# A change to a kernel

A Trainium2 kernel in raw Bass. Each change is traced through the code before it is run; then its result is given, and at the end why.

## The inputs

From the reference program:

~~~python
D_MODEL = 1024
BATCH = 1
SEQ = 256
DEPTH = 1
DEC_BATCH = 8
DEC_SEQ = 1
PAST_LEN = 2048
PAGE_SIZE = 128
N_META = 16
RET_HEADS = 4
RET_DK = 128
RET_DV = 256
RET_QK = RET_HEADS * RET_DK
RET_V = RET_HEADS * RET_DV
CHUNK = 128
LEAD_PAD = (-N_META) % CHUNK
ROPE_BASE = 10000.0
POOL_WINDOWS = (2, 4, 8, 16)
POOL_GROUPS = 4
POOL_GROUP_DIM = D_MODEL // 8
POOL_WIDTH = POOL_GROUPS * POOL_GROUP_DIM
POOL_BUF = max(POOL_WINDOWS) - 1
N_EXPERTS = 32
TOP_K = 4
D_FF = D_MODEL
SWIGLU_LIMIT = 7.0
SWIGLU_ALPHA = 1.702
MOE_BLOCK = 128
EPS = 1e-6
IN_WIDTHS = (RET_QK, RET_QK, RET_V, RET_V, POOL_WIDTH, D_MODEL, D_MODEL)
IN_TOTAL = sum(IN_WIDTHS)
IN_SPLITS = tuple(int(s) for s in np.cumsum(IN_WIDTHS)[:-1])
kernel_name = "gated_retention_pool_moe_step"
_drawn_inputs = setup_inputs
def setup_inputs(seed: int = 0) -> dict:
    key = jax.random.key(seed)
    ks = jax.random.split(key, 24)
    f32 = jnp.float32
    nrm = lambda k, shape, s: jax.random.normal(k, shape, f32) * s
    return {
        "x_prompt": nrm(ks[0], (BATCH, SEQ, D_MODEL), 1.0),
        "x_sample": nrm(ks[1], (DEC_BATCH, DEC_SEQ, D_MODEL), 1.0),
        "state_ret": nrm(ks[2], (DEPTH, DEC_BATCH, RET_HEADS, RET_DK, RET_DV), 0.5),
        "state_pool": nrm(ks[3], (DEPTH, DEC_BATCH, POOL_BUF, POOL_WIDTH), 1.0),
        "meta_tokens": nrm(ks[4], (N_META, D_MODEL), 1.0),
        "norm_mix": 1.0 + nrm(ks[5], (DEPTH, D_MODEL), 0.05),
        "w_in": nrm(ks[6], (DEPTH, D_MODEL, IN_TOTAL), D_MODEL ** -0.5),
        "ret_gn": 1.0 + nrm(ks[7], (DEPTH, RET_V), 0.05),
        "pool_w": nrm(ks[8], (DEPTH, POOL_GROUPS, POOL_GROUP_DIM, POOL_GROUP_DIM), POOL_GROUP_DIM ** -0.5),
        "pool_scale": 1.0 + nrm(ks[9], (DEPTH, POOL_WIDTH), 0.05),
        "w_ret_branch": nrm(ks[10], (DEPTH, RET_V, D_MODEL), RET_V ** -0.5),
        "w_pool_branch": nrm(ks[11], (DEPTH, POOL_WIDTH, D_MODEL), POOL_WIDTH ** -0.5),
        "w_out": nrm(ks[12], (DEPTH, D_MODEL, D_MODEL), D_MODEL ** -0.5),
        "norm_ffn": 1.0 + nrm(ks[13], (DEPTH, D_MODEL), 0.05),
        "w_router": nrm(ks[14], (DEPTH, D_MODEL, N_EXPERTS), D_MODEL ** -0.5),
        "b_router": nrm(ks[15], (DEPTH, N_EXPERTS), 0.01),
        "w_gate_up": nrm(ks[16], (DEPTH, N_EXPERTS, D_MODEL, 2 * D_FF), D_MODEL ** -0.5),
        "b_gate_up": nrm(ks[17], (DEPTH, N_EXPERTS, 2 * D_FF), 0.02),
        "w_down": nrm(ks[18], (DEPTH, N_EXPERTS, D_FF, D_MODEL), D_FF ** -0.5),
        "b_down": nrm(ks[19], (DEPTH, N_EXPERTS, D_MODEL), 0.02),
        "norm_final": 1.0 + nrm(ks[20], (D_MODEL,), 0.05),
    }
def setup_inputs(seed=0):
    import zlib
    import numpy as np
    out = dict(_drawn_inputs(seed))
    spreads = {}
    factors = {'b_gate_up': 5.648, 'b_down': 6.54}
    for name, (base, spread) in spreads.items():
        noise = np.random.default_rng([zlib.crc32(name.encode()), seed]).standard_normal(out[name].shape)
        drawn = base * np.exp(spread * noise) if base else spread * noise
        out[name] = __import__('jax').numpy.asarray(drawn.astype(out[name].dtype))
    for name, factor in factors.items():
        out[name] = (out[name] * factor).astype(out[name].dtype)
    return out
~~~

## The kernel

This version passes the check below. Parts that the changes do not touch are left out, as marked.

~~~python
from contextlib import ExitStack
import numpy as np
import concourse.bass as bass
from concourse import mybir
F32 = mybir.dt.float32
F32R = mybir.dt.float32r
I32 = mybir.dt.int32
U32 = mybir.dt.uint32
ALU = mybir.AluOpType
ACT = mybir.ActivationFunctionType
AX = mybir.AxisListType
P = 128
D = 1024
KD = D // P
NPR, NS, NM = 256, 8, 16
NT = NPR + NS
NA = NT + NM
H, DK, DV = 4, 128, 256
PG = 4
WINDOWS = (2, 4, 8, 16)
PBUF = 15
NE = 32
TOPK = 4
CAP = 64
NPASS = -(-NT // CAP)
NPAIR = NE // 2
ALPHA, LIMIT = 1.702, 7.0
EPS = 1e-6
PAST = 2048
FAR = 4096.0
SLOT = 2048
RING = 12
STAGE = 2
ORDER = ([(0, "gu", k) for k in range(8)] + [(1, "gu", k) for k in range(2)] + [(0, "dn", k) for k in range(4)]
         + [(1, "gu", k) for k in range(2, 8)] + [(1, "dn", k) for k in range(4)])
NCH = len(ORDER)
def ends_banks(i):
    return ORDER[i][1:] == ("gu", KD - 1)
COUNTED = [i for i in range(NCH) if not ends_banks(i)]
V0, K0, Q0, P0, G0, GA0, GB0 = 0, 8, 12, 16, 20, 28, 36
PROJ = [*range(8, 16), *range(4, 8), *range(0, 4), *range(24, 28), *range(16, 24), *range(28, 36), *range(36, 44)]
N_IN = len(PROJ)
T_POOL, T_YB, T_YA, T_OUT, T_END = 44, 48, 56, 64, 72
AUX_BANKS = {}
AUX_AFTER = {n: [] for n in range(-1, T_END)}
def _aux(after, name, banks):
    AUX_BANKS[name] = banks
    AUX_AFTER[after].append(name)
# ... lines 49 to 66 left out
AUX = [a for n in range(-1, T_END) for a in AUX_AFTER[n]]
AUX_AT = {a: i for i, a in enumerate(AUX)}
def bank_owner(i):
    last = 0
    for j in range(i):
        if set(AUX_BANKS[AUX[j]]) & set(AUX_BANKS[AUX[i]]):
            last = j + 1
    return last
CHUNKS = ([("in", n) for n in range(0, N_IN, 2)] + [("pb", c) for c in range(2)]
          + [("ret", c) for c in range(4)] + [("out", c) for c in range(4)])
MIX_SLOTS = 4
C_PB = N_IN // 2
C_RET, C_OUT = C_PB + 2, C_PB + 6
def last_tile(i):
    kind, c = CHUNKS[i]
    return {"in": c + 1, "pb": T_YB + 4 * c + 3, "ret": T_YA + 2 * c + 1, "out": T_OUT + 2 * c + 1}[kind]
ROOT_AFTER = {21: 0, 23: 1, 35: 2}
CONST = {}
# ... lines 85 to 90 left out
N_CONST = _o + (-_o) % 4
def constants():
    c = np.zeros((P, N_CONST), np.float32)
    def put(name, v):
        o, w = CONST[name]
        c[:, o:o + w] = v
# ... lines 97 to 120 left out
def log_decay():
    return np.log1p(-np.exp2(np.float32(-5.0) - np.arange(H, dtype=np.float32))).astype(np.float32)
CHUNK_DEC = [float(np.exp(np.float32(P) * g)) for g in log_decay()]
STEP_DEC = [float(np.exp(g)) for g in log_decay()]
def build(nc, ins, outs):
# ... lines 126 to 128 left out
    with ExitStack() as ctx:
        def sem(name):
            return ctx.enter_context(nc.semaphore(name))
        mixer_only = ExitStack()
        def sb(name, n, dt=F32, where=ctx):
            return where.enter_context(nc.sbuf_tensor(name, [P, n], dt))
        def msb(name, n):
            return sb(name, n, F32, mixer_only)
        ring = sb("ring", RING * SLOT)
        def slot(s):
            return ring[:, s * SLOT:(s + 1) * SLOT]
        early = [4 * SLOT]
        def in_ring(n):
            o = early[0]
            early[0] += n
            assert early[0] <= 8 * SLOT
            return ring[:, o:o + n]
# ... lines 146 to 157 left out
        def const(name):
            o, w = CONST[name]
            return consts[:, o:o + w]
# ... lines 161 to 166 left out
        norm_mix, gn_w, pool_scale, norm_ffn = (params[:, a:b] for a, b in ((0, 8), (8, 16), (16, 20), (20, 28)))
# ... lines 168 to 172 left out
        sumsq, rms, rstd = small[:, 40:43], small[:, 44:47], small[:, 48:51]
# ... lines 174 to 211 left out
        squares = qk[:, D:2 * D]
        z_sq = rs[:, 0:D]
        mixer_only.close()
        stage_hi = [sb(f"stage_hi{i}", SLOT, F32R) for i in range(STAGE)]
        stage_lo = [sb(f"stage_lo{i}", SLOT, F32R) for i in range(STAGE)]
        xe = sb("xe", KD * P).rearrange("p (k c) -> p k c", k=KD)
        x_parts = sb("x_parts", KD * 2 * P, F32R).rearrange("p (k j s c) -> p k j s c", k=KD, j=2, s=2)
        act_parts = sb("act_parts", KD * P, F32R).rearrange("p (k s c) -> p k s c", k=KD, s=2)
# ... lines 220 to 224 left out
        g_T = sb("g_T", 2 * NT).rearrange("p (j t) -> p j t", j=2)
        w_final = xe.rearrange("p k c -> p (k c)")
        out_sq = h_raw[:, 0:D]
        psum = ctx.enter_context(nc.psum_tensor("psum", [P, 8, 512], F32))
        def banks(a, n=1):
            return psum[:, a:a + n].rearrange("p b c -> p (b c)")
# ... lines 231 to 235 left out
        expert_in = [sem(f"expert_in{s}") for s in range(RING)]
# ... lines 237 to 252 left out
                             "place_ready"))
        dve_step, act_step, pool_step = sem("dve_step"), sem("act_step"), sem("pool_step")
        dve_loop = sem("dve_loop")
        chunk_used, split_hi, split_lo = sem("chunk_used"), sem("split_hi"), sem("split_lo")
        one_hot_ready, gated_ready, gathered, xe_dve, xe_act, x_hi, x_lo = (
            sem(n) for n in ("one_hot_ready", "gated_ready", "gathered", "xe_dve", "xe_act", "x_hi", "x_lo"))
        gu_done, raw_ready, hidden_turned, hidden_took, gate_clipped, silu_ready, act_ready = (
            sem(n) for n in ("gu_done", "raw_ready", "hidden_turned", "hidden_took", "gate_clipped", "silu_ready",
                             "act_ready"))
# ... lines 262 to 266 left out
        class Steps:
            def __init__(self, eng, s):
                self.eng, self.s, self.n, self.base = eng, s, 0, 0
            def __call__(self, ins):
                self.n += 1
                ins.then_inc(self.s, 1)
                return ins
            def wait(self):
                self.eng.wait_ge(self.s, self.n + self.base)
        def wait_taken(eng, n):
            if n < T_YB:
                eng.wait_ge(act_took, n + 1)
            elif n < T_OUT:
                eng.wait_ge(dve_took, n - T_YB + 1)
            else:
                eng.wait_ge(act_took, T_YB + n - T_OUT + 1)
        TILES = ((0, P), (P, P), (2 * P, NS))
        gu_w = ins["w_gate_up"].rearrange("l e (k p) f -> (l e) p k f", p=P)
        dn_w = ins["w_down"].rearrange("l e (k p) f -> (l e) p k f", p=P)
        def wait_used(eng, it, i):
            if i < 0:
                it, i = it - 1, i + NCH
            if ends_banks(i):
                eng.wait_ge(gu_done, 4 * (2 * it + ORDER[i][0]) + 4)
            else:
                eng.wait_ge(chunk_used, len(COUNTED) * it + COUNTED.index(i) + 1 + STAGE)
        def load_chunk(sp, p, i):
            j, part, k = ORDER[i]
            e, s = 2 * p + j, i % RING
            if part == "gu":
                src = gu_w[bass.ds(e, 1), :, k, :].rearrange("a p f -> p (a f)")
                sp.dma_start(slot(s), src).then_inc(expert_in[s], 16)
            else:
                src = dn_w[bass.ds(e, 1), :, 2 * k:2 * k + 2, :].rearrange("a p k f -> p (a k) f")
                sp.dma_start(slot(s).rearrange("p (k f) -> p k f", k=2), src).then_inc(expert_in[s], 16)
        block = ctx.enter_context(nc.Block())
        @block.sync
        def _(sp):
# ... lines 305 to 343 left out
            for s in range(MIX_SLOTS):
                sp.wait_ge(tile_done, last_tile(len(CHUNKS) - MIX_SLOTS + s) + 1)
                load_chunk(sp, 0, 8 + s)
            def pair(it, p, first=0):
                for i in range(first, NCH):
                    sp.wait_ge(split_lo, NCH * it + i + 1 - RING)
                    load_chunk(sp, p, i)
            pair(0, 0, RING)
            with sp.Fori(1, NPAIR) as p:
# ... lines 353 to 356 left out
                with sp.If(pairs > r * NPAIR):
                    with sp.Fori(0, NPAIR) as p:
                        pair(r * NPAIR + p, p)
            sp.wait_ge(split_lo, NCH * pairs)
            sp.dma_start(w_final, ins["norm_final"].rearrange("(a d) -> a d", a=1).broadcast_to([P, D])).then_inc(
                final_in, 16)
            for t, (c0, n) in enumerate(TILES):
# ... lines 364 to 372 left out
        def _(pool):
            step = Steps(pool, pool_step)
            nc.gpsimd.memset(tok[0:64, 2, :], 0.0).then_inc(cleared, 1)
            nc.gpsimd.dma_start(consts[:, :], ins["consts"]).then_inc(consts_in, 16)
            for o, name, n in ((0, "norm_mix", 8), (8, "ret_gn", 8), (16, "pool_scale", 4), (20, "norm_ffn", 8)):
                pool.dma_start(rows[o:o + n, 0:P], ins[name].rearrange("l (a p) -> (l a) p", p=P)).then_inc(rows_in, 16)
# ... lines 379 to 385 left out
            pool.dma_start(w_router, ins["w_router"].rearrange("l (k p) e -> p (l k) e", p=P)).then_inc(misc_in, 16)
            pool.dma_start(b_router[:, :], ins["b_router"].broadcast_to([P, NE])).then_inc(misc_in, 16)
            pool.dma_start(pool_sample[0, :, 0:PBUF - 1, :], state_pool[0, :, 1:PBUF, :]).then_inc(stored, 16)
            def only_k(b):
                if b >= 2:
                    pool.wait_ge(aux_done, AUX_AT[("outer", b - 2)] + 1)
                nc.gpsimd.tensor_scalar(k_only[0:NS, b % 2].rearrange("p h d -> p (h d)"), k_sm[0:NS, :],
                                        ident[0:NS, b:b + 1], None, ALU.mult).then_inc(k_only_ready, 1)
            def decay_state(b):
                pool.wait_ge(state_in[b % 4], 16 * (b // 4 + 1))
                for h in range(H):
                    last = nc.gpsimd.tensor_scalar(state_s[:, b % 4, h], state_s[:, b % 4, h], STEP_DEC[h], None,
                                                   ALU.mult)
                last.then_inc(state_decayed, 1)
# ... lines 400 to 402 left out
            for g, w in enumerate(WINDOWS):
# ... lines 404 to 418 left out
                nc.gpsimd.tensor_tensor(pooled[:, g, NPR:NT], hist_sum[:, g], p_s[:, g],
                                        ALU.subtract).then_inc(pooled_ready, 1)
            pool.wait_ge(aux_took, AUX_AT[("k", 3)] + 1)
            only_k(0)
# ... lines 423 to 439 left out
            pool.dma_start(pool_sample[0, :, PBUF - 1, :], p_rows[32:32 + NS, :]).then_inc(stored, 16)
            nc.gpsimd.memset(route[:, :, :, :], 0.0).then_inc(zeroed, 1)
            nc.gpsimd.memset(top_f[:, :, :], float(NE)).then_inc(zeroed, 1)
            pool.wait_ge(h_T_ready, KD)
            pool.wait_ge(chosen_ready, 1)
            nc.gpsimd.memset(g_T[:, :, :], 0.0).then_inc(chunk_used, STAGE)
            nc.gpsimd.memset(out_sb[:, :, :], 0.0).then_inc(out_ready, 4)
            pool.wait_ge(out_ready, 4)
            pool.dma_start(out_sb[0:NE, 0, :], ins["b_down"].rearrange("l e d -> (l e) d")).then_inc(bias_in, 16)
        @block.tensor
        def _(pe):
# ... lines 451 to 525 left out
            def read_state(b):
                pe.wait_ge(aux_took, AUX_AT[("outer", b)] + 1)
                for h in range(H):
                    for v in range(2):
                        m = 2 * h + v
                        last = mm(psum[:, 3, m * NS + b:m * NS + b + 1], state_s[:, b % 4, h, v * P:(v + 1) * P],
                                  q_s[:, h, b:b + 1], start=True, stop=True)
                last.then_inc(outer_read, 1)
# ... lines 534 to 550 left out
            for n in range(T_END):
# ... lines 552 to 559 left out
                elif n < T_YB:
# ... lines 561 to 564 left out
                    pe.wait_ge(pooled_ready, g + 1)
                    mm(o[:, 0:NT], pool_w[:, g], pooled[:, g], start=True, stop=True).then_inc(tile_done, 1)
                    continue
                elif n < T_YA:
# ... lines 569 to 630 left out
            last.then_inc(placed, 1)
            pe.wait_ge(gated_ready, 1)
            for t, (c0, n) in enumerate(TILES):
                last = pe.transpose(psum[0:NE, 3, c0:c0 + n], gates[0:n, t], ident[0:n, 0:n])
            last.then_inc(gates_turned, 1)
            def scatter(it):
                pe.wait_ge(out_ready, 4 * it + 4)
                pe.wait_ge(g_T_ready, 2 * it + 2)
                for d in range(KD):
                    if d >= 2:
                        pe.wait_ge(y_added, KD * it + d - 1)
                    for j in range(2):
                        last = mm(psum[:, 6 + d % 2, 0:NT], out_sb[:, j, d * P:(d + 1) * P], g_T[:, j], start=j == 0,
                                  stop=j == 1)
                    last.then_inc(scattered, 1)
            def chunk(it, i):
                j, part, k = ORDER[i]
                hi, lo = stage_hi[i % STAGE], stage_lo[i % STAGE]
                pe.wait_ge(split_lo, NCH * it + i + 1)
                if part == "gu":
                    x = x_parts[:, k, j].rearrange("p s c -> p (s c)")
                    if k == 0 and j == 0:
                        pe.wait_ge(x_lo, it + 1)
                    for n in range(4):
                        mm(psum[:, n], x, hi[:, n * 512:(n + 1) * 512], start=k == 0, stop=False)
                        last = mm(psum[:, n], x, lo[:, n * 512:(n + 1) * 512], start=False, stop=k == KD - 1)
                        if ends_banks(i):
                            last.then_inc(gu_done, 1)
                    if not ends_banks(i):
                        last.then_inc(chunk_used, 1)
                else:
                    if k == 0:
                        pe.wait_ge(act_ready, 2 * it + j + 1)
                        if j == 1:
                            pe.wait_ge(g_T_ready, 2 * it + 4)
                    for f in (2 * k, 2 * k + 1):
                        x = act_parts[:, f].rearrange("p s c -> p (s c)")
                        for n in range(2):
                            c = (f % 2) * D + n * 512
                            mm(psum[:, 4 + n], x, hi[:, c:c + 512], start=f == 0, stop=False)
                            last = mm(psum[:, 4 + n], x, lo[:, c:c + 512], start=False, stop=f == KD - 1)
                    last.then_inc(chunk_used, 1)
            def turn_hidden(it, j):
                e = 2 * it + j
                if j == 0:
                    pe.wait_ge(y_added, KD * it + KD)
                for m in range(16):
                    if m % 4 == 0:
                        pe.wait_ge(raw_ready, 4 * e + 1 + m // 4)
                    last = mm(psum[:, 6 + m // 8, (m % 8) * CAP:(m % 8 + 1) * CAP], h_raw[:, m * P:(m + 1) * P],
                              const("twin"), start=True, stop=True)
                    if m % 8 == 7:
                        last.then_inc(hidden_turned, 1)
            def pair(it):
                pe.wait_ge(one_hot_ready, it + 1)
                pe.wait_ge(out_ready, 4 * it + 4)
                for k in range(KD):
                    for t, (_, n) in enumerate(TILES):
                        last = mm(psum[:, 4 + k // 4, (k % 4) * P:(k % 4 + 1) * P], normed[0:n, t, k * P:(k + 1) * P],
                                  one_hot[0:n, t].rearrange("p j c -> p (j c)"), start=t == 0, stop=t == 2)
                last.then_inc(gathered, 1)
                scatter(it)
                for i in range(NCH):
                    if ORDER[i] == (1, "gu", 0):
                        turn_hidden(it, 0)
                    if ORDER[i] == (1, "dn", 0):
                        turn_hidden(it, 1)
                        pe.wait_ge(gated_ready, it + 2)
                        pe.wait_ge(out_ready, 4 * it + 6)
                        for j in range(2):
                            for t, (c0, n) in enumerate(TILES):
                                last = pe.transpose(psum[:, 4 + j, c0:c0 + n],
                                                    gated[0:n, t, j].rearrange("p s c -> p (s c)"), ident[0:n, 0:n])
                        last.then_inc(gates_turned, 1)
                    chunk(it, i)
            pe.wait_ge(pairs_ready, 1)
            pe.wait_ge(bias_in, 16)
            pe.wait_ge(h_T_ready, KD)
# ... lines 709 to 713 left out
            scatter(pairs)
            pe.wait_ge(y_added, KD * pairs + KD)
            for t, (c0, n) in enumerate(TILES):
                for d in range(KD):
# ... lines 718 to 720 left out
        def _(act_e):
            step = Steps(act_e, act_step)
            A = nc.scalar.activation
# ... lines 724 to 728 left out
            for t, n in enumerate((P, P, 48)):
                A(rms[0:n, t:t + 1], sumsq[0:n, t:t + 1], ACT.Sqrt, bias=const("eps")[0:n], scale=1.0 / D).then_inc(
                    rms_done, 1)
            act_e.wait_ge(params_ready, 2)
            for k in range(KD):
                act_e.wait_ge(x_turned, k + 1)
                A(u_T[:, k, 0:NT], psum[:, 4 + k % 4, 0:NT], ACT.Copy, scale=norm_mix[:, k:k + 1]).then_inc(u_ready, 1)
                A(u_T[:, k, NT:NA], psum[:, 4 + k % 4, 288:304], ACT.Copy, scale=norm_mix[:, k:k + 1]).then_inc(
                    u_ready, 1)
            for n in range(T_YB):
# ... lines 739 to 776 left out
            for n in range(T_OUT, T_END):
                act_e.wait_ge(tile_done, n + 1)
                nc.scalar.copy(u_T[:, n - T_OUT, 0:NT], psum[:, n % 3, 0:NT]).then_inc(act_took, 1)
            act_e.wait_ge(ret_out, 16)
            for t, (_, n) in enumerate(TILES):
                act_e.wait_ge(h_ready, t + 1)
                A(z_sq[0:n], tok[0:n, t], ACT.Square, accum_out=sumsq[0:n, t:t + 1]).then_inc(sq_done, 1)
                act_e.wait_ge(sq_done, t + 1)
            for t, (_, n) in enumerate(TILES):
                A(rms[0:n, t:t + 1], sumsq[0:n, t:t + 1], ACT.Sqrt, bias=const("eps")[0:n], scale=1.0 / D).then_inc(
                    rms_done, 1)
            for k in range(KD):
                act_e.wait_ge(xn_turned, k + 1)
                A(xn_T[:, k], psum[:, 1 + k % 2, 0:NT], ACT.Copy, scale=norm_ffn[:, k:k + 1]).then_inc(xn_T_ready, 1)
            act_e.wait_ge(neg_ready, 1)
            act_e.wait_ge(zeroed, 2)
            for t, (_, n) in enumerate(TILES):
                A(expd[0:n, t], logits[0:n, t], ACT.Exp, bias=neg_top[0:n, t:t + 1]).then_inc(exp_ready, 1)
            for k in range(KD):
                act_e.wait_ge(h_turned, k + 1)
                nc.scalar.copy(y_T[:, k], psum[:, 6 + k % 2, 0:NT]).then_inc(h_T_ready, 1)
            act_e.wait_ge(gates_turned, 1)
            act_e.wait_ge(chunk_used, STAGE)
            nc.scalar.copy(g_T[0:NE, 0], psum[0:NE, 3, 0:NT]).then_inc(g_T_ready, 2)
            def split(it, i):
                act_e.wait_ge(expert_in[i % RING], 16 * (2 * it + i // RING + 1))
                wait_used(act_e, it, i - STAGE)
                nc.scalar.copy(stage_hi[i % STAGE][:, :], slot(i % RING)).then_inc(split_hi, 1)
            def take_hidden(it, j):
                e = 2 * it + j
                for n in range(4):
                    act_e.wait_ge(gu_done, 4 * e + n + 1)
                    nc.scalar.copy(h_raw[:, n * 512:(n + 1) * 512], psum[:, n]).then_inc(raw_ready, 1)
            def take_down(it, j):
                wait_used(act_e, it, ORDER.index((j, "dn", 3)))
                for n in range(2):
                    nc.scalar.copy(out_sb[:, j, n * 512:(n + 1) * 512], psum[:, 4 + n]).then_inc(out_ready, 1)
            def silu(it, j):
                act_e.wait_ge(gate_clipped, 2 * it + j + 1)
                A(hs[:, :, :], hg[:, :, :], ACT.Silu, scale=ALPHA).then_inc(silu_ready, 1)
            def pair(it):
                split(it, 0)
                split(it, 1)
                act_e.wait_ge(gathered, it + 1)
                for k in range(4, KD):
                    last = A(xe[:, k], psum[:, 5, (k - 4) * P:(k - 3) * P], ACT.Copy, scale=norm_ffn[:, k:k + 1])
                last.then_inc(xe_act, 1)
                act_e.wait_ge(xe_act, it + 1)
                act_e.wait_ge(xe_dve, it + 1)
                nc.scalar.copy(x_parts[:, :, :, 0].rearrange("p k j c -> p (k j) c"),
                               xe.rearrange("p k (j c) -> p (k j) c", j=2)).then_inc(x_hi, 1)
                for i in range(2, 9):
                    split(it, i)
                take_hidden(it, 0)
                split(it, 9)
                split(it, 10)
                silu(it, 0)
                for i in range(11, 16):
                    split(it, i)
                take_down(it, 0)
                for i in range(16, 21):
                    split(it, i)
                take_hidden(it, 1)
                split(it, 21)
                act_e.wait_ge(gates_turned, it + 2)
                for j in range(2):
                    nc.scalar.copy(g_T[:, j], psum[:, 4 + j, 0:NT]).then_inc(g_T_ready, 1)
                silu(it, 1)
                split(it, 22)
                split(it, 23)
                take_down(it, 1)
            act_e.wait_ge(pairs_ready, 1)
            pairs = act_e.value_load(pairs_i[0:1, 0:1], min_val=NPAIR, max_val=NPAIR * NPASS)
# ... lines 850 to 853 left out
            for t, (_, n) in enumerate(TILES):
                act_e.wait_ge(y_taken, t + 1)
                A(out_sq[0:n], normed[0:n, t], ACT.Square, accum_out=sumsq[0:n, t:t + 1]).then_inc(y_sq, 1)
                act_e.wait_ge(y_sq, t + 1)
            for t, (_, n) in enumerate(TILES):
                A(rms[0:n, t:t + 1], sumsq[0:n, t:t + 1], ACT.Sqrt, bias=const("eps")[0:n], scale=1.0 / D).then_inc(
                    y_rms, 1)
        @block.vector
        def _(dve):
            V = nc.vector
# ... lines 864 to 942 left out
            for t, n in enumerate((P, P, 48)):
                V.tensor_scalar(normed[0:n, t], tok[0:n, t], rstd[0:n, t:t + 1], None, ALU.mult).then_inc(x_scaled, 1)
            for n in range(T_OUT):
                if K0 <= n < P0:
# ... lines 947 to 961 left out
                elif T_YB <= n < T_YA:
                    d = n - T_YB
                    dve.wait_ge(tile_done, n + 1)
                    dve.wait_ge(act_took, N_IN)
                    V.tensor_tensor(gate_b[:, d], psum[:, n % 3, 0:NT], gate_b[:, d], ALU.mult).then_inc(dve_took, 1)
                elif T_YA <= n:
                    d = n - T_YA
# ... lines 969 to 991 left out
            for t, (_, n) in enumerate(TILES):
                V.tensor_scalar(normed[0:n, t], tok[0:n, t], rstd[0:n, t:t + 1], None, ALU.mult).then_inc(xn_ready, 1)
            dve.wait_ge(logits_done, 1)
            dve.wait_ge(zeroed, 2)
# ... lines 996 to 1031 left out
            V.tensor_tensor(gates[:, :, :], gates[:, :, :],
                            gate_rec.rearrange("p (t a) -> p t a", a=1).broadcast_to([P, 3, NE]),
                            ALU.mult).then_inc(gated_ready, 1)
            dve.wait_ge(gated_ready, 1)
            step(V.tensor_scalar(gates_s[:, :, :], gates[:, :, :], 1.0 / ALPHA, None, ALU.mult))
            step(V.tensor_scalar(place[:, :, :], chosen[:, :, :], -FAR, FAR, ALU.mult, ALU.add))
# ... lines 1038 to 1049 left out
            V.tensor_copy(pairs_i[0:1, 0:1], pairs_f).then_inc(pairs_ready, 1)
            loop = Steps(dve, dve_loop)
            iota = const("iota").rearrange("p (t j c) -> p t j c", t=1, j=1).broadcast_to([P, 3, 2, CAP])
            nf = norm_ffn[:, 0:4].rearrange("p (k c) -> p k c", c=1).broadcast_to([P, 4, P])
            def bias(e, m0):
                return b_gu[:, bass.ds(e, 1), m0:m0 + KD].rearrange("p a (m c) -> p (a m) c", c=1).broadcast_to(
                    [P, KD, CAP])
            def split(it, i):
                dve.wait_ge(split_hi, NCH * it + i + 1)
                V.tensor_tensor(stage_lo[i % STAGE][:, :], slot(i % RING), stage_hi[i % STAGE][:, :].bitcast(F32),
                                ALU.subtract).then_inc(split_lo, 1)
            def add_scattered(it, tiles):
                for d in tiles:
                    dve.wait_ge(scattered, KD * it + d + 1)
                    V.tensor_tensor(y_T[:, d], y_T[:, d], psum[:, 6 + d % 2, 0:NT], ALU.add).then_inc(y_added, 1)
            def swiglu(it, j, p):
                e, n = 2 * p + j, 2 * it + j
                dve.wait_ge(hidden_turned, 2 * n + 1)
                V.tensor_tensor(hg, psum[:, 6].rearrange("p (m c) -> p m c", m=KD), bias(e, 0),
                                ALU.add).then_inc(hidden_took, 1)
                dve.wait_ge(hidden_took, 2 * n + 1)
                V.tensor_scalar(hg, hg, LIMIT, None, ALU.min).then_inc(gate_clipped, 1)
                dve.wait_ge(hidden_turned, 2 * n + 2)
                V.tensor_tensor(hu, psum[:, 7].rearrange("p (m c) -> p m c", m=KD), bias(e, KD),
                                ALU.add).then_inc(hidden_took, 1)
                dve.wait_ge(hidden_took, 2 * n + 2)
                loop(V.tensor_scalar(hu, hu, LIMIT, -LIMIT, ALU.min, ALU.max))
                loop.wait()
                dve.wait_ge(silu_ready, n + 1)
                loop(V.scalar_tensor_tensor(hg, hu, 1.0, hs, ALU.add, ALU.mult))
                loop.wait()
                loop(V.tensor_copy(act_parts[:, :, 0], hg))
                loop.wait()
                V.tensor_tensor(act_parts[:, :, 1], hg, act_parts[:, :, 0].bitcast(F32), ALU.subtract).then_inc(
                    act_ready, 1)
            LOOP_STEPS = 6
            def pair(r, p):
                it = r * NPAIR + p
                loop.base, loop.n = it * LOOP_STEPS, 0
                dve.wait_ge(place_ready, r + 1)
                V.tensor_tensor(one_hot, iota, place[:, :, bass.ds(2 * p, 2)].rearrange(
                    "p t (j c) -> p t j c", c=1).broadcast_to([P, 3, 2, CAP]), ALU.is_equal).then_inc(one_hot_ready, 1)
                split(it, 0)
                split(it, 1)
                dve.wait_ge(one_hot_ready, it + 1)
                for j in range(2):
                    last = V.tensor_tensor(
                        gated[:, :, j], one_hot[:, :, j].rearrange("p t (s c) -> p t s c", s=1).broadcast_to(
                            [P, 3, 2, CAP]),
                        gates_s[:, :, bass.ds(2 * p + j, 1)].rearrange("p t (s c) -> p t s c", s=1).broadcast_to(
                            [P, 3, 2, CAP]), ALU.mult)
                last.then_inc(gated_ready, 1)
                dve.wait_ge(gathered, it + 1)
                V.tensor_tensor(xe[:, 0:4], psum[:, 4].rearrange("p (k c) -> p k c", k=4), nf, ALU.mult).then_inc(
                    xe_dve, 1)
                dve.wait_ge(x_hi, it + 1)
                V.tensor_tensor(x_parts[:, :, :, 1].rearrange("p k j c -> p (k j) c"),
                                xe.rearrange("p k (j c) -> p (k j) c", j=2),
                                x_parts[:, :, :, 0].bitcast(F32).rearrange("p k j c -> p (k j) c"),
                                ALU.subtract).then_inc(x_lo, 1)
                add_scattered(it, range(KD))
                for i in range(2, 10):
                    split(it, i)
                swiglu(it, 0, p)
                for i in range(10, 22):
                    split(it, i)
                swiglu(it, 1, p)
                split(it, 22)
                split(it, 23)
                assert loop.n == LOOP_STEPS
            dve.wait_ge(pairs_ready, 1)
            pairs = dve.value_load(pairs_i[0:1, 0:1], min_val=NPAIR, max_val=NPAIR * NPASS)
            with dve.Fori(0, NPASS) as r:
                with dve.If(pairs > r * NPAIR):
                    with dve.Fori(0, NPAIR) as p:
                        pair(r, p)
                    V.tensor_scalar(place[:, :, :], place[:, :, :], float(CAP), None, ALU.subtract).then_inc(
                        place_ready, 1)
            add_scattered(pairs, range(KD))
# ... lines 1129 to 1136 left out
            for t, (_, n) in enumerate(TILES):
                V.scalar_tensor_tensor(normed[0:n, t], normed[0:n, t], rstd[0:n, t:t + 1], w_final[0:n], ALU.mult,
                                       ALU.mult).then_inc(y_ready, 1)
_INS = ["x_prompt", "x_sample", "state_ret", "state_pool", "meta_tokens", "norm_mix", "w_in", "ret_gn", "pool_w",
        "pool_scale", "w_ret_branch", "w_pool_branch", "w_out", "norm_ffn", "w_router", "b_router", "w_gate_up",
        "b_gate_up", "w_down", "b_down", "norm_final"]
_OUTS = [(1, NPR, D), (NS, 1, D), (1, 1, H, DK, DV), (1, 1, PBUF, PG * P), (1, NS, H, DK, DV), (1, NS, PBUF, PG * P)]
def kernel(**inputs):
    import numpy as _np
    import concourse.bacc as _bacc
    from concourse.bass_utils import run_bass_kernel_spmd as _run
    nc = _bacc.Bacc("TRN2", target_bir_lowering=False, num_devices=1)
    arrays = {f"in_{n}": _np.ascontiguousarray(inputs[n]) for n in _INS}
    arrays["in_consts"] = constants()
    ins = {n[3:]: nc.dram_tensor(n, a.shape, F32, kind="ExternalInput").ap() for n, a in arrays.items()}
    outs = [nc.dram_tensor(f"out_{i}", s, F32, kind="ExternalOutput").ap() for i, s in enumerate(_OUTS)]
    build(nc, ins, outs)
    r = _run(nc, [arrays], core_ids=[0])
    return tuple(r.results[0][f"out_{i}"] for i in range(len(_OUTS)))
~~~

## The check

Each version is built for the chip and then run in the instruction-level simulator with its race detector on. The run must end, and the outputs must be finite and agree with the reference within bounds. A version can fail by a data race, a semaphore race, a deadlock, NaN or inf, wrong values, a read of memory that it has not written, or a refusal by the build. The simulator fills memory that was never written with NaN and refuses most reads of bytes that still belong to an earlier tile.

## Change 1, to the kernel above

~~~diff
--- before.py
+++ after.py
@@ -30,13 +30,16 @@
 FAR = 4096.0
 SLOT = 2048
 RING = 12
-STAGE = 2
+STAGE = 4
+HALF = SLOT // 2
 ORDER = ([(0, "gu", k) for k in range(8)] + [(1, "gu", k) for k in range(2)] + [(0, "dn", k) for k in range(4)]
          + [(1, "gu", k) for k in range(2, 8)] + [(1, "dn", k) for k in range(4)])
 NCH = len(ORDER)
-def ends_banks(i):
-    return ORDER[i][1:] == ("gu", KD - 1)
-COUNTED = [i for i in range(NCH) if not ends_banks(i)]
+UNITS = [(*c, h) for c in ORDER for h in range(2)]
+NU = len(UNITS)
+def ends_banks(u):
+    return UNITS[u][1:3] == ("gu", KD - 1)
+COUNTED = [u for u in range(NU) if not ends_banks(u)]
 V0, K0, Q0, P0, G0, GA0, GB0 = 0, 8, 12, 16, 20, 28, 36
 PROJ = [*range(8, 16), *range(4, 8), *range(0, 4), *range(24, 28), *range(16, 24), *range(28, 36), *range(36, 44)]
 N_IN = len(PROJ)
@@ -212,8 +215,8 @@
         squares = qk[:, D:2 * D]
         z_sq = rs[:, 0:D]
         mixer_only.close()
-        stage_hi = [sb(f"stage_hi{i}", SLOT, F32R) for i in range(STAGE)]
-        stage_lo = [sb(f"stage_lo{i}", SLOT, F32R) for i in range(STAGE)]
+        stage_hi = [sb(f"stage_hi{i}", HALF, F32R) for i in range(STAGE)]
+        stage_lo = [sb(f"stage_lo{i}", HALF, F32R) for i in range(STAGE)]
         xe = sb("xe", KD * P).rearrange("p (k c) -> p k c", k=KD)
         x_parts = sb("x_parts", KD * 2 * P, F32R).rearrange("p (k j s c) -> p k j s c", k=KD, j=2, s=2)
         act_parts = sb("act_parts", KD * P, F32R).rearrange("p (k s c) -> p k s c", k=KD, s=2)
@@ -253,9 +256,9 @@
                              "place_ready"))
         dve_step, act_step, pool_step = sem("dve_step"), sem("act_step"), sem("pool_step")
         dve_loop = sem("dve_loop")
-        chunk_used, split_hi, split_lo = sem("chunk_used"), sem("split_hi"), sem("split_lo")
-        one_hot_ready, gated_ready, gathered, xe_dve, xe_act, x_hi, x_lo = (
-            sem(n) for n in ("one_hot_ready", "gated_ready", "gathered", "xe_dve", "xe_act", "x_hi", "x_lo"))
+        half_used, split_hi, split_lo = sem("half_used"), sem("split_hi"), sem("split_lo")
+        one_hot_ready, gated_ready, gathered, xe_ready, x_hi, x_lo = (
+            sem(n) for n in ("one_hot_ready", "gated_ready", "gathered", "xe_ready", "x_hi", "x_lo"))
         gu_done, raw_ready, hidden_turned, hidden_took, gate_clipped, silu_ready, act_ready = (
             sem(n) for n in ("gu_done", "raw_ready", "hidden_turned", "hidden_took", "gate_clipped", "silu_ready",
                              "act_ready"))
@@ -283,13 +286,14 @@
         TILES = ((0, P), (P, P), (2 * P, NS))
         gu_w = ins["w_gate_up"].rearrange("l e (k p) f -> (l e) p k f", p=P)
         dn_w = ins["w_down"].rearrange("l e (k p) f -> (l e) p k f", p=P)
-        def wait_used(eng, it, i):
-            if i < 0:
-                it, i = it - 1, i + NCH
-            if ends_banks(i):
-                eng.wait_ge(gu_done, 4 * (2 * it + ORDER[i][0]) + 4)
+        def wait_used(eng, it, u):
+            if u < 0:
+                it, u = it - 1, u + NU
+            if ends_banks(u):
+                j, _, _, h = UNITS[u]
+                eng.wait_ge(gu_done, 4 * (2 * it + j) + 2 * h + 2)
             else:
-                eng.wait_ge(chunk_used, len(COUNTED) * it + COUNTED.index(i) + 1 + STAGE)
+                eng.wait_ge(half_used, len(COUNTED) * it + COUNTED.index(u) + 1 + STAGE)
         def load_chunk(sp, p, i):
             j, part, k = ORDER[i]
             e, s = 2 * p + j, i % RING
@@ -346,7 +350,7 @@
                 load_chunk(sp, 0, 8 + s)
             def pair(it, p, first=0):
                 for i in range(first, NCH):
-                    sp.wait_ge(split_lo, NCH * it + i + 1 - RING)
+                    sp.wait_ge(split_lo, NU * it + 2 * (i + 1 - RING))
                     load_chunk(sp, p, i)
             pair(0, 0, RING)
             with sp.Fori(1, NPAIR) as p:
@@ -357,7 +361,7 @@
                 with sp.If(pairs > r * NPAIR):
                     with sp.Fori(0, NPAIR) as p:
                         pair(r * NPAIR + p, p)
-            sp.wait_ge(split_lo, NCH * pairs)
+            sp.wait_ge(split_lo, NU * pairs)
             sp.dma_start(w_final, ins["norm_final"].rearrange("(a d) -> a d", a=1).broadcast_to([P, D])).then_inc(
                 final_in, 16)
             for t, (c0, n) in enumerate(TILES):
@@ -442,7 +446,7 @@
             nc.gpsimd.memset(top_f[:, :, :], float(NE)).then_inc(zeroed, 1)
             pool.wait_ge(h_T_ready, KD)
             pool.wait_ge(chosen_ready, 1)
-            nc.gpsimd.memset(g_T[:, :, :], 0.0).then_inc(chunk_used, STAGE)
+            nc.gpsimd.memset(g_T[:, :, :], 0.0).then_inc(half_used, STAGE)
             nc.gpsimd.memset(out_sb[:, :, :], 0.0).then_inc(out_ready, 4)
             pool.wait_ge(out_ready, 4)
             pool.dma_start(out_sb[0:NE, 0, :], ins["b_down"].rearrange("l e d -> (l e) d")).then_inc(bias_in, 16)
@@ -643,33 +647,32 @@
                         last = mm(psum[:, 6 + d % 2, 0:NT], out_sb[:, j, d * P:(d + 1) * P], g_T[:, j], start=j == 0,
                                   stop=j == 1)
                     last.then_inc(scattered, 1)
-            def chunk(it, i):
-                j, part, k = ORDER[i]
-                hi, lo = stage_hi[i % STAGE], stage_lo[i % STAGE]
-                pe.wait_ge(split_lo, NCH * it + i + 1)
+            def use(it, u):
+                j, part, k, h = UNITS[u]
+                hi, lo = stage_hi[u % STAGE], stage_lo[u % STAGE]
+                pe.wait_ge(split_lo, NU * it + u + 1)
                 if part == "gu":
                     x = x_parts[:, k, j].rearrange("p s c -> p (s c)")
-                    if k == 0 and j == 0:
+                    if u == 0:
                         pe.wait_ge(x_lo, it + 1)
-                    for n in range(4):
-                        mm(psum[:, n], x, hi[:, n * 512:(n + 1) * 512], start=k == 0, stop=False)
-                        last = mm(psum[:, n], x, lo[:, n * 512:(n + 1) * 512], start=False, stop=k == KD - 1)
-                        if ends_banks(i):
+                    for n in range(2):
+                        mm(psum[:, 2 * h + n], x, hi[:, n * 512:(n + 1) * 512], start=k == 0, stop=False)
+                        last = mm(psum[:, 2 * h + n], x, lo[:, n * 512:(n + 1) * 512], start=False, stop=k == KD - 1)
+                        if ends_banks(u):
                             last.then_inc(gu_done, 1)
-                    if not ends_banks(i):
-                        last.then_inc(chunk_used, 1)
+                    if not ends_banks(u):
+                        last.then_inc(half_used, 1)
                 else:
-                    if k == 0:
+                    f = 2 * k + h
+                    if f == 0:
                         pe.wait_ge(act_ready, 2 * it + j + 1)
                         if j == 1:
                             pe.wait_ge(g_T_ready, 2 * it + 4)
-                    for f in (2 * k, 2 * k + 1):
-                        x = act_parts[:, f].rearrange("p s c -> p (s c)")
-                        for n in range(2):
-                            c = (f % 2) * D + n * 512
-                            mm(psum[:, 4 + n], x, hi[:, c:c + 512], start=f == 0, stop=False)
-                            last = mm(psum[:, 4 + n], x, lo[:, c:c + 512], start=False, stop=f == KD - 1)
-                    last.then_inc(chunk_used, 1)
+                    x = act_parts[:, f].rearrange("p s c -> p (s c)")
+                    for n in range(2):
+                        mm(psum[:, 4 + n], x, hi[:, n * 512:(n + 1) * 512], start=f == 0, stop=False)
+                        last = mm(psum[:, 4 + n], x, lo[:, n * 512:(n + 1) * 512], start=False, stop=f == KD - 1)
+                    last.then_inc(half_used, 1)
             def turn_hidden(it, j):
                 e = 2 * it + j
                 if j == 0:
@@ -690,10 +693,10 @@
                                   one_hot[0:n, t].rearrange("p j c -> p (j c)"), start=t == 0, stop=t == 2)
                 last.then_inc(gathered, 1)
                 scatter(it)
-                for i in range(NCH):
-                    if ORDER[i] == (1, "gu", 0):
+                for u in range(NU):
+                    if UNITS[u] == (1, "gu", 0, 0):
                         turn_hidden(it, 0)
-                    if ORDER[i] == (1, "dn", 0):
+                    if UNITS[u] == (1, "dn", 0, 0):
                         turn_hidden(it, 1)
                         pe.wait_ge(gated_ready, it + 2)
                         pe.wait_ge(out_ready, 4 * it + 6)
@@ -702,7 +705,7 @@
                                 last = pe.transpose(psum[:, 4 + j, c0:c0 + n],
                                                     gated[0:n, t, j].rearrange("p s c -> p (s c)"), ident[0:n, 0:n])
                         last.then_inc(gates_turned, 1)
-                    chunk(it, i)
+                    use(it, u)
             pe.wait_ge(pairs_ready, 1)
             pe.wait_ge(bias_in, 16)
             pe.wait_ge(h_T_ready, KD)
@@ -796,54 +799,48 @@
                 act_e.wait_ge(h_turned, k + 1)
                 nc.scalar.copy(y_T[:, k], psum[:, 6 + k % 2, 0:NT]).then_inc(h_T_ready, 1)
             act_e.wait_ge(gates_turned, 1)
-            act_e.wait_ge(chunk_used, STAGE)
+            act_e.wait_ge(half_used, STAGE)
+            A(sumsq[0:1, 0:1], sumsq[0:1, 0:1], ACT.Silu)
             nc.scalar.copy(g_T[0:NE, 0], psum[0:NE, 3, 0:NT]).then_inc(g_T_ready, 2)
-            def split(it, i):
-                act_e.wait_ge(expert_in[i % RING], 16 * (2 * it + i // RING + 1))
-                wait_used(act_e, it, i - STAGE)
-                nc.scalar.copy(stage_hi[i % STAGE][:, :], slot(i % RING)).then_inc(split_hi, 1)
+            def split(it, *units):
+                for u in units:
+                    i, h = u // 2, u % 2
+                    if h == 0:
+                        act_e.wait_ge(expert_in[i % RING], 16 * (2 * it + i // RING + 1))
+                    wait_used(act_e, it, u - STAGE)
+                    nc.scalar.copy(stage_hi[u % STAGE][:, :], slot(i % RING)[:, h * HALF:(h + 1) * HALF]).then_inc(
+                        split_hi, 1)
             def take_hidden(it, j):
                 e = 2 * it + j
                 for n in range(4):
                     act_e.wait_ge(gu_done, 4 * e + n + 1)
                     nc.scalar.copy(h_raw[:, n * 512:(n + 1) * 512], psum[:, n]).then_inc(raw_ready, 1)
             def take_down(it, j):
-                wait_used(act_e, it, ORDER.index((j, "dn", 3)))
+                wait_used(act_e, it, UNITS.index((j, "dn", 3, 1)))
                 for n in range(2):
                     nc.scalar.copy(out_sb[:, j, n * 512:(n + 1) * 512], psum[:, 4 + n]).then_inc(out_ready, 1)
             def silu(it, j):
                 act_e.wait_ge(gate_clipped, 2 * it + j + 1)
                 A(hs[:, :, :], hg[:, :, :], ACT.Silu, scale=ALPHA).then_inc(silu_ready, 1)
             def pair(it):
-                split(it, 0)
-                split(it, 1)
-                act_e.wait_ge(gathered, it + 1)
-                for k in range(4, KD):
-                    last = A(xe[:, k], psum[:, 5, (k - 4) * P:(k - 3) * P], ACT.Copy, scale=norm_ffn[:, k:k + 1])
-                last.then_inc(xe_act, 1)
-                act_e.wait_ge(xe_act, it + 1)
-                act_e.wait_ge(xe_dve, it + 1)
+                split(it, 0, 1, 2, 3)
+                act_e.wait_ge(xe_ready, 2 * it + 2)
                 nc.scalar.copy(x_parts[:, :, :, 0].rearrange("p k j c -> p (k j) c"),
                                xe.rearrange("p k (j c) -> p (k j) c", j=2)).then_inc(x_hi, 1)
-                for i in range(2, 9):
-                    split(it, i)
+                split(it, *range(4, 18))
                 take_hidden(it, 0)
-                split(it, 9)
-                split(it, 10)
+                split(it, 18, 19)
                 silu(it, 0)
-                for i in range(11, 16):
-                    split(it, i)
+                split(it, *range(20, 32))
                 take_down(it, 0)
-                for i in range(16, 21):
-                    split(it, i)
+                split(it, *range(32, 42))
                 take_hidden(it, 1)
-                split(it, 21)
+                split(it, 42, 43)
+                silu(it, 1)
                 act_e.wait_ge(gates_turned, it + 2)
                 for j in range(2):
                     nc.scalar.copy(g_T[:, j], psum[:, 4 + j, 0:NT]).then_inc(g_T_ready, 1)
-                silu(it, 1)
-                split(it, 22)
-                split(it, 23)
+                split(it, *range(44, 48))
                 take_down(it, 1)
             act_e.wait_ge(pairs_ready, 1)
             pairs = act_e.value_load(pairs_i[0:1, 0:1], min_val=NPAIR, max_val=NPAIR * NPASS)
@@ -1050,19 +1047,22 @@
             V.tensor_copy(pairs_i[0:1, 0:1], pairs_f).then_inc(pairs_ready, 1)
             loop = Steps(dve, dve_loop)
             iota = const("iota").rearrange("p (t j c) -> p t j c", t=1, j=1).broadcast_to([P, 3, 2, CAP])
-            nf = norm_ffn[:, 0:4].rearrange("p (k c) -> p k c", c=1).broadcast_to([P, 4, P])
+            def nf(q):
+                return norm_ffn[:, 4 * q:4 * q + 4].rearrange("p (k c) -> p k c", c=1).broadcast_to([P, 4, P])
             def bias(e, m0):
                 return b_gu[:, bass.ds(e, 1), m0:m0 + KD].rearrange("p a (m c) -> p (a m) c", c=1).broadcast_to(
                     [P, KD, CAP])
-            def split(it, i):
-                dve.wait_ge(split_hi, NCH * it + i + 1)
-                V.tensor_tensor(stage_lo[i % STAGE][:, :], slot(i % RING), stage_hi[i % STAGE][:, :].bitcast(F32),
-                                ALU.subtract).then_inc(split_lo, 1)
+            def split(it, *units):
+                for u in units:
+                    i, h = u // 2, u % 2
+                    dve.wait_ge(split_hi, NU * it + u + 1)
+                    V.tensor_tensor(stage_lo[u % STAGE][:, :], slot(i % RING)[:, h * HALF:(h + 1) * HALF],
+                                    stage_hi[u % STAGE][:, :].bitcast(F32), ALU.subtract).then_inc(split_lo, 1)
             def add_scattered(it, tiles):
                 for d in tiles:
                     dve.wait_ge(scattered, KD * it + d + 1)
                     V.tensor_tensor(y_T[:, d], y_T[:, d], psum[:, 6 + d % 2, 0:NT], ALU.add).then_inc(y_added, 1)
-            def swiglu(it, j, p):
+            def swiglu(it, j, p, meanwhile):
                 e, n = 2 * p + j, 2 * it + j
                 dve.wait_ge(hidden_turned, 2 * n + 1)
                 V.tensor_tensor(hg, psum[:, 6].rearrange("p (m c) -> p m c", m=KD), bias(e, 0),
@@ -1074,6 +1074,7 @@
                                 ALU.add).then_inc(hidden_took, 1)
                 dve.wait_ge(hidden_took, 2 * n + 2)
                 loop(V.tensor_scalar(hu, hu, LIMIT, -LIMIT, ALU.min, ALU.max))
+                split(it, meanwhile)
                 loop.wait()
                 dve.wait_ge(silu_ready, n + 1)
                 loop(V.scalar_tensor_tensor(hg, hu, 1.0, hs, ALU.add, ALU.mult))
@@ -1089,8 +1090,7 @@
                 dve.wait_ge(place_ready, r + 1)
                 V.tensor_tensor(one_hot, iota, place[:, :, bass.ds(2 * p, 2)].rearrange(
                     "p t (j c) -> p t j c", c=1).broadcast_to([P, 3, 2, CAP]), ALU.is_equal).then_inc(one_hot_ready, 1)
-                split(it, 0)
-                split(it, 1)
+                split(it, 0, 1)
                 dve.wait_ge(one_hot_ready, it + 1)
                 for j in range(2):
                     last = V.tensor_tensor(
@@ -1100,22 +1100,25 @@
                             [P, 3, 2, CAP]), ALU.mult)
                 last.then_inc(gated_ready, 1)
                 dve.wait_ge(gathered, it + 1)
-                V.tensor_tensor(xe[:, 0:4], psum[:, 4].rearrange("p (k c) -> p k c", k=4), nf, ALU.mult).then_inc(
-                    xe_dve, 1)
+                for q in range(2):
+                    V.tensor_tensor(xe[:, 4 * q:4 * q + 4], psum[:, 4 + q].rearrange("p (k c) -> p k c", k=4),
+                                    nf(q), ALU.mult).then_inc(xe_ready, 1)
+                add_scattered(it, (0, 1))
+                split(it, 2)
+                add_scattered(it, (2,))
                 dve.wait_ge(x_hi, it + 1)
                 V.tensor_tensor(x_parts[:, :, :, 1].rearrange("p k j c -> p (k j) c"),
                                 xe.rearrange("p k (j c) -> p (k j) c", j=2),
                                 x_parts[:, :, :, 0].bitcast(F32).rearrange("p k j c -> p (k j) c"),
                                 ALU.subtract).then_inc(x_lo, 1)
-                add_scattered(it, range(KD))
-                for i in range(2, 10):
-                    split(it, i)
-                swiglu(it, 0, p)
-                for i in range(10, 22):
-                    split(it, i)
-                swiglu(it, 1, p)
-                split(it, 22)
-                split(it, 23)
+                add_scattered(it, (3,))
+                split(it, 3)
+                add_scattered(it, (4, 5, 6, 7))
+                split(it, *range(4, 20))
+                swiglu(it, 0, p, 20)
+                split(it, *range(21, 44))
+                swiglu(it, 1, p, 44)
+                split(it, *range(45, 48))
                 assert loop.n == LOOP_STEPS
             dve.wait_ge(pairs_ready, 1)
             pairs = dve.value_load(pairs_i[0:1, 0:1], min_val=NPAIR, max_val=NPAIR * NPASS)
~~~

### Trace

**Step 1. Hunks in order.**
- Constants: `STAGE` 2→4, `HALF` = 1024, `UNITS` (NU = 48). `ends_banks` holds for u = 14, 15, 38, 39, so `COUNTED` has 44 entries.
- `stage_hi/lo`: 4 × 1024 instead of 2 × 2048, same bytes.
- Semaphores: `chunk_used`→`half_used`; `xe_dve`, `xe_act`→`xe_ready`.
- `wait_used`: counts in units.
- SP: `split_lo` thresholds doubled.
- Pool: the `g_T` memset adds 4 to `half_used`.
- PE: `use` per half; banks 2h+n for "gu", 4+n for "dn".
- ACT: new `A(sumsq[0:1, 0:1], sumsq[0:1, 0:1], ACT.Silu)`; half splits; bank-5 copies removed; `silu(it, 1)` moved before the `g_T` copies.
- DVE: `nf(q)`, half splits, both `xe` halves, interleaved `add_scattered`, a split inside `swiglu`.

**Step 2. Counts.** Unit ranges: (0,gu) 0–15, (1,gu,0–1) 16–19, (0,dn) 20–27, (1,gu,2–7) 28–39, (1,dn) 40–47.
- ACT split(0, 0) calls `wait_used(0, -4)`, which becomes it = −1, u = 44, index 40: −44+40+1+4 = 1. Units 1–3 give 2, 3, 4. The memset's 4 meets them.
- u = 4 waits for 5, the use of unit 0, which shares stage 0.
- u = 18 waits for `gu_done` ≥ 2 (unit 14, two increments) and u = 19 for ≥ 4. For j = 1 the values are 6 and 8.
- SP with it = 0, i = 12 waits for `split_lo` ≥ 2, both halves of slot 0. With it = 1, i = 0 it waits for 26: units 24, 25 are chunk 12, slot 0.
- 48 % 4 = 0, so stage indices carry across trips.

The counts agree.

**Step 3. Start of pair, deadlock?** ACT runs splits 0–3 and then waits for `xe_ready` ≥ 2it+2. DVE runs split 0, 1, the gated products, waits for `gathered`, and writes both `xe` halves. It then runs add 0, add 1, split 2, add 2, waits for `x_hi`, writes `x_lo`, and runs add 3, split 3, add 4–7. PE's scatter d needs `y_added` ≥ 8it+d−1, so d = 3 needs add 1 and d = 5 needs add 3. Add 3 follows `x_hi`, which needs only `xe_ready`. No cycle forms.

**Step 4. First expert boundary.** PE runs `turn_hidden(it, 0)` before unit 16, which needs `raw_ready` up to 4e+4.
- ACT splits 16 and 17 need uses 12 and 13, then `take_hidden` needs `gu_done` from uses 14 and 15. All are reachable.
- ACT splits 18 and 19 come next, then `silu` waits for `gate_clipped`.
- DVE splits up to 19 and enters `swiglu`, where `gate_clipped` precedes `split(it, 20)`.
- ACT split 20 follows `silu` and needs use 16, which PE does after the turn.
- PE use 20 needs `act_ready`, which DVE gives after split 20 and `silu_ready`.

The chain completes. Unit 16 overwrites banks 0, 1 only after the `raw_ready` waits.

**Step 5. Second boundary.** Before unit 40 PE runs `turn_hidden(it, 1)`, the transposes (after `out_ready` ≥ 4it+6, from `take_down(0)`, which precedes ACT split 32), and then use 40. Use 40 waits for `act_ready` ≥ 2it+2 and `g_T_ready` ≥ 2it+4.
- ACT: splits 40 and 41 need uses 36 and 37. `take_hidden(1)` follows, then splits 42 and 43 (`gu_done` 6, 8), `silu(1)`, the `g_T` copies, and `split(it, *range(44, 48))`.
- ACT split 44 runs `wait_used(act_e, it, 40)`. Unit 40 is counted, with index 40 − 4 = 36, so it waits for `half_used` ≥ 44it+41. For it = 0 the memset's 4 plus uses of units 0–13 and 16–37 (14+22 = 36) give 40. The value 41 comes only with use 40.

**Step 6. Does `swiglu(it, 1, p, 44)` close a cycle?** Inside `swiglu`, `split(it, meanwhile)` stands before the lines that end in `.then_inc(act_ready, 1)`.
- DVE split 44 has `dve.wait_ge(split_hi, NU * it + u + 1)`, i.e. ≥ 45, which is ACT's 45th copy, split 44.
- ACT split 44 needs `half_used` ≥ 41, i.e. PE use 40.
- Use 40 is (1, "dn", 0, 0), so f = 0 and `pe.wait_ge(act_ready, 2 * it + j + 1)` needs ≥ 2.
- `act_ready` is 1 after the first `swiglu`. Its second increment is at the end of this `swiglu`, behind DVE's wait for `split_hi` ≥ 45.

DVE waits on ACT, ACT on PE, PE on DVE. No other printed line increments `half_used` after the memset. The first boundary escapes this because split 20 reuses the stage of unit 16, a "gu" unit that needs no `act_ready`. This cycle is certain on every schedule in trip it = 0.

**Step 7. Is anything met earlier? The added Silu.** `A(sumsq[0:1, 0:1], sumsq[0:1, 0:1], ACT.Silu)` reads and writes one fp32 SBUF element.
- The previous writer is the `Square` with `accum_out`, followed by `act_e.wait_ge(sq_done, t + 1)`, so the read is ordered and the element is written.
- The previous reader is the `Sqrt` into `rms` on the same engine, which increments `rms_done`. ACT's later `act_e.wait_ge(xn_turned, k + 1)` plausibly depends on it: `rstd` feeds `normed`, then `xn_ready`, then the PE transposes. The DVE wait on `rms_done` and the PE waits are left out.
- The next writer is the final `Square`, which lies after the deadlock point.
- The next ACT instruction touches `g_T` and bank 3, which are disjoint from it.

A race here is not shown by the printed lines.

**Step 8. Removed ACT block.** The waits on `gathered`, `xe_act` and `xe_dve` go.
- `xe_ready` ≥ 2it+2 covers both DVE writes before ACT reads `xe`.
- DVE reads banks 4 and 5 after `gathered`. PE next writes them at use 20, after `act_ready`, which DVE increments later.
- Scatter writes only banks 6 and 7. Its d = 2 waits for add 0 on the same bank.
- The overwrite of `x_parts` in trip it+1 lies beyond the hang.
- `nf(1)` is `norm_ffn[:, 4:8]`, in range. DVE takes one PSUM input, which the Trainium skill, PSUM — Partial Sum Buffer, allows.

**Step 9. Stage and swiglu ordering.** DVE's write of `stage_lo[u % 4]` follows `split_hi`, which follows use u−4, so the old contents are consumed. The split inserted between the `hu` clamp and `loop.wait()` touches only stage and ring buffers. `hs` is rewritten by `silu(1)` after `gate_clipped` ≥ 2, which DVE issues after the first `swiglu`'s waits. Ring slot halves are read after `expert_in`, waited at h = 0 on ACT before both copies.

**Step 10. Forecast.** The cycle of Step 6 follows from printed lines alone and occurs on every schedule in the first pair. The only earlier candidate is the write-after-read on `sumsq` in Step 7, which is possible only if unseen waits fail to order it. The run is expected to stop in a deadlock at unit 44 of trip 0.

Verdict before the run: it deadlocks (chance of passing: 2 in 100).

### Result

The version deadlocked.

~~~text
DeadlockException: Deadlock detected!
simulate(): machine quiescent with 7 timeline(s) still parked — deadlock:
  Core 0: ACT waits for PE, PE waits for DVE, DVE waits for ACT.
  The program has branches, so an instruction said to be still to come may never run.
  Core 0: ACT is stuck at I-3043 (TensorCopy, kernel.py:811): half_used (Sem173) is 40 and must be >= 41. PE I-2018 (Matmult, kernel.py:660) adds 1 on each pass of its loop, and PE is stuck in that loop at I-2375; 43 more instructions would add to it.
  Core 0: PE is stuck at I-2375 (RegisterAlu, just before kernel.py:673): act_ready (Sem188) is 1 and must be >= 2. DVE I-3673 (TensorTensor, kernel.py:1084) adds 1 on each pass of its loop, and DVE is stuck in that loop at I-3799; 1 more instruction would add to it.
  Core 0: DVE is stuck at I-3799 (TensorTensor, kernel.py:1059): split_hi (Sem174) is 44 and must be >= 45. ACT I-2797 (TensorCopy, kernel.py:811) adds 1 on each pass of its loop, and ACT is stuck in that loop at I-3043; 47 more instructions would add to it.
  Core 0: SP is stuck at I-3910 (FusedRegOps, just before kernel.py:305): split_lo (Sem175) is 44 and must be >= 46. DVE I-3490 (TensorTensor, kernel.py:1059) adds 1 on each pass of its loop, and DVE is stuck in that loop at I-3799; 47 more instructions would add to it.
  Core 0: PL is stuck at I-3897 (EventSemaphore, just after kernel.py:452): barrier_Pool_Activation_PE_DVE_SP_gather (Sem96) is 0 and must be >= 4. SP I-3894 (Drain) would add 1, but comes 136 instructions after I-3910, where SP is stuck; 3 more instructions would add to it.
~~~

## Why change 1 failed

Another version passed the same check. Against the failing version:

~~~diff
--- before.py
+++ after.py
@@ -1062,7 +1062,7 @@
                 for d in tiles:
                     dve.wait_ge(scattered, KD * it + d + 1)
                     V.tensor_tensor(y_T[:, d], y_T[:, d], psum[:, 6 + d % 2, 0:NT], ALU.add).then_inc(y_added, 1)
-            def swiglu(it, j, p, meanwhile):
+            def swiglu(it, j, p, *meanwhile):
                 e, n = 2 * p + j, 2 * it + j
                 dve.wait_ge(hidden_turned, 2 * n + 1)
                 V.tensor_tensor(hg, psum[:, 6].rearrange("p (m c) -> p m c", m=KD), bias(e, 0),
@@ -1074,7 +1074,7 @@
                                 ALU.add).then_inc(hidden_took, 1)
                 dve.wait_ge(hidden_took, 2 * n + 2)
                 loop(V.tensor_scalar(hu, hu, LIMIT, -LIMIT, ALU.min, ALU.max))
-                split(it, meanwhile)
+                split(it, *meanwhile)
                 loop.wait()
                 dve.wait_ge(silu_ready, n + 1)
                 loop(V.scalar_tensor_tensor(hg, hu, 1.0, hs, ALU.add, ALU.mult))
@@ -1117,8 +1117,8 @@
                 split(it, *range(4, 20))
                 swiglu(it, 0, p, 20)
                 split(it, *range(21, 44))
-                swiglu(it, 1, p, 44)
-                split(it, *range(45, 48))
+                swiglu(it, 1, p)
+                split(it, *range(44, 48))
                 assert loop.n == LOOP_STEPS
             dve.wait_ge(pairs_ready, 1)
             pairs = dve.value_load(pairs_i[0:1, 0:1], min_val=NPAIR, max_val=NPAIR * NPASS)
~~~

The fault is `swiglu(it, 1, p, 44)`, which puts DVE's split of unit 44 ahead of the line ending `.then_inc(act_ready, 1)`.

- That split waits for `split_hi` ≥ 45, ACT's copy of unit 44 (I-3799, value 44).
- Unit 44 reuses stage 44 % 4 = 0, last held by unit 40. ACT's `wait_used(act_e, it, u - STAGE)` therefore needs `half_used` ≥ 36 + 1 + 4 = 41. The memset's 4 plus the uses of units 0–13 and 16–37 (14 + 22) give 40 (I-3043).
- Unit 40 is (1, "dn", 0, 0), and its use waits on `pe.wait_ge(act_ready, 2 * it + j + 1)`, which is ≥ 2. The value is 1 (I-2375), and the second increment stands behind DVE's stuck split.

SP and Pool are stuck only behind this cycle.

The rule comes from the code: a split placed before `act_ready` must not reuse the stage of a unit whose use waits for that `act_ready`. `swiglu(it, 0, p, 20)` stays in the passing version because unit 20 reuses the stage of unit 16, a "gu" unit with no such wait.

The repair, `swiglu(it, 1, p)` followed by `split(it, *range(44, 48))`, moves split 44 after the increment, and `*meanwhile` permits the empty call. This removes the cycle and is a cure. The waits cannot be met on any schedule, so a chip would hang too (not run).

The trace in hindsight. The forecast was right. Step 6 decided it, using the count of Step 5. The message gives the same cycle and values: `half_used` 40 against 41, `act_ready` 1 against 2, `split_hi` 44 against 45.

One sentence of Step 6 is false: "No other printed line increments `half_used` after the memset." Every counted `use` increments it, 36 times before the hang. The true fact is that PE's next increment is use 40.

Step 7 rested on left-out waits for `rms_done`. The passing version keeps the `Silu` on `sumsq`, so the race detector does not object to it, which settles nothing about the chip. The trace named no second fault.

To carry over. When a stage-refilling step is moved into the middle of a routine that ends in a semaphore increment, find which unit last held that stage slot (u − `STAGE`) and check whether its consumer waits for that increment. Do this for each call site, since one may be safe and the next a cycle.
